# A change to a kernel

A Trainium2 kernel in Tile. Each change is traced through the code before it is run; then its result is given, and at the end why.

## The inputs

From the reference program:

~~~python
D_MODEL = 1024
BATCH = 1
SEQ = 512
DEPTH = 2
CHUNK = 64
SB_HEADS = 4
SB_HEAD_DIM = 64
SB_BLOCK = 128
GDN_HEADS = 4
GDN_HEAD_DIM = 128
GDN_CONV = 4
SC_WIDTH = 256
SC_CONV = 3
D_FF = 2816
PLE_DIM = 256
LN_EPS = 1e-5
NORM_EPS = 1e-6
ALPHA = (2 * DEPTH) ** 0.25
BETA = (8 * DEPTH) ** -0.25
SB_WIDTH = SB_HEADS * SB_HEAD_DIM
GDN_WIDTH = GDN_HEADS * GDN_HEAD_DIM
MIX_WIDTH = SB_WIDTH + GDN_WIDTH + SC_WIDTH
OFF_SB = 3 * SB_WIDTH
OFF_GDN_QKV = OFF_SB + 3 * GDN_WIDTH
OFF_GDN_Z = OFF_GDN_QKV + GDN_WIDTH
OFF_GDN_A = OFF_GDN_Z + GDN_HEADS
OFF_GDN_B = OFF_GDN_A + GDN_HEADS
IN_COLS = OFF_GDN_B + 3 * SC_WIDTH
kernel_name = 'hybrid_streaming_encoder_block'
_drawn_inputs = setup_inputs
def setup_inputs(seed: int = 0) -> dict:
    key = jax.random.key(seed)
    ks = jax.random.split(key, 16)
    def nrm(k, shape, scale):
        return scale * jax.random.normal(k, shape, jnp.float32)
    dt = jnp.exp(jax.random.uniform(ks[9], (DEPTH, GDN_HEADS), jnp.float32,
                                    math.log(1e-3), math.log(1e-1)))
    return {
        'x': nrm(ks[0], (BATCH, SEQ, D_MODEL), 1.0),
        'p': nrm(ks[1], (DEPTH, BATCH, SEQ, PLE_DIM), 1.0),
        'ln_g': 1.0 + nrm(ks[2], (DEPTH, 4, D_MODEL), 0.02),
        'ln_b': nrm(ks[3], (DEPTH, 4, D_MODEL), 0.02),
        'ffn_w_in': nrm(ks[4], (DEPTH, 2, D_MODEL, 2 * D_FF), D_MODEL ** -0.5),
        'ffn_w_out': nrm(ks[5], (DEPTH, 2, D_FF, D_MODEL), BETA * D_FF ** -0.5),
        'mix_w_in': nrm(ks[6], (DEPTH, D_MODEL, IN_COLS), D_MODEL ** -0.5),
        'gdn_conv_w': nrm(ks[7], (DEPTH, GDN_CONV, 3 * GDN_WIDTH), GDN_CONV ** -0.5),
        'gdn_a_log': jnp.log(jax.random.uniform(ks[8], (DEPTH, GDN_HEADS), jnp.float32, 1.0, 16.0)),
        'gdn_dt_bias': jnp.log(jnp.expm1(dt)),
        'gdn_norm_w': 1.0 + nrm(ks[10], (DEPTH, GDN_HEAD_DIM), 0.02),
        'sc_conv_w': nrm(ks[11], (DEPTH, SC_CONV, SC_WIDTH), SC_CONV ** -0.5),
        'mix_w_out': nrm(ks[12], (DEPTH, MIX_WIDTH, D_MODEL), BETA * MIX_WIDTH ** -0.5),
        'ple_w_proj': nrm(ks[13], (DEPTH, PLE_DIM, D_MODEL), BETA * PLE_DIM ** -0.5),
        'ple_w_gate': nrm(ks[14], (DEPTH, D_MODEL, D_MODEL), D_MODEL ** -0.5),
        'ple_b_gate': nrm(ks[15], (DEPTH, D_MODEL), 0.02),
    }
def setup_inputs(seed=0):
    import zlib
    import numpy as np
    out = dict(_drawn_inputs(seed))
    spreads = {}
    factors = {'gdn_norm_w': 8.0, 'ple_b_gate': 8.0}
    for name, (base, spread) in spreads.items():
        noise = np.random.default_rng([zlib.crc32(name.encode()), seed]).standard_normal(out[name].shape)
        drawn = base * np.exp(spread * noise) if base else spread * noise
        out[name] = __import__('jax').numpy.asarray(drawn.astype(out[name].dtype))
    for name, factor in factors.items():
        out[name] = (out[name] * factor).astype(out[name].dtype)
    return out
~~~

## The kernel

This version passes the check below.

~~~python
import math
from contextlib import ExitStack
import concourse.bass as bass
import concourse.tile as tile
from concourse import mybir
from concourse.masks import make_identity
from concourse._compat import with_exitstack
F16 = mybir.dt.float16
F32 = mybir.dt.float32
BF16 = mybir.dt.bfloat16
AF = mybir.ActivationFunctionType
ALU = mybir.AluOpType
PSUM = bass.MemoryType.PSUM
NOSYNC = mybir.DependencyInfo(mybir.DependencyClass.NoSync, mybir.DependencyReason.SCHED_ONLY)
P = 128
D = 1024
KD = D // P
S = 512
NT = S // P
DFF = 2816
MF = DFF // P
DEPTH = 2
ALPHA = (2 * DEPTH) ** 0.25
LN_EPS = 1e-5
NORM_EPS = 1e-6
WS = 256.0
IWS = 1.0 / WS
class Block:
    def __init__(self, ctx, tc, ins, out):
        self.tc, self.nc, self.ins, self.out = tc, tc.nc, ins, out
        nc = self.nc
        pool = lambda name, **k: ctx.enter_context(tc.tile_pool(name=name, **k))
        self.const = pool("const", bufs=1)
        self.act = pool("act", bufs=1)
        self.rawp = pool("rawp", bufs=2)
        self.w1 = pool("w1", bufs=5)
        self.w2 = pool("w2", bufs=4)
        self.tmp = pool("tmp", bufs=6)
        self.small = pool("small", bufs=4)
        self.dram = pool("dram", bufs=2, space=bass.MemoryType.DRAM)
        self.psa = pool("psa", bufs=3, space=PSUM)
        self.psb = pool("psb", bufs=5, space=PSUM)
        self.pending = []
        self.constants()
    def bank(self, name, shape=(P, 512)):
        return self.psb.tile(list(shape), F32, name=name, tag="psb")
    def acc(self, name):
        return self.psa.tile([P, 512], F32, name=name, tag="psa")
    def t2(self, name, shape=(P, 512), dt=F32):
        return self.tmp.tile(list(shape), dt, name=name, tag="t2")
    def constants(self):
        nc, const = self.nc, self.const
        self.ident = const.tile([P, P], F32, name="ident")
        make_identity(nc, self.ident)
        self.mhalf = const.tile([P, 16], F32, name="mhalf")
        nc.gpsimd.memset(self.mhalf, -0.5)
        self.ones = const.tile([P, P], F32, name="ones")
        nc.gpsimd.memset(self.ones, 1.0)
        def select(t, pattern, op, base, mult, fill=0.0):
            nc.gpsimd.affine_select(
                t, t, pattern=pattern, compare_op=op, fill=fill, base=base, channel_multiplier=mult
            )
        self.uin = const.tile([P, 2, 64], F32, name="uin")
        nc.gpsimd.memset(self.uin, 1.0)
        select(self.uin, [[64, 2], [1, 64]], ALU.is_ge, 0, -1)
        select(self.uin, [[-64, 2], [0, 64]], ALU.is_ge, 0, 1)
        self.lst = const.tile([P, 2, 64], F32, name="lst")
        nc.gpsimd.memset(self.lst, 1.0)
        select(self.lst, [[-64, 2], [-1, 64]], ALU.is_gt, 0, 1)
        select(self.lst, [[64, 2], [0, 64]], ALU.is_ge, 63, -1)
        self.usw = const.tile([P, 2, 64], F32, name="usw")
        nc.vector.tensor_copy(self.usw[:, 0], self.uin[:, 1])
        nc.vector.tensor_copy(self.usw[:, 1], self.uin[:, 0])
        self.sel = const.tile([P, 2, P], F32, name="sel")
        nc.gpsimd.memset(self.sel, 0.0)
        for c in range(2):
            nc.gpsimd.memset(self.sel[64 * c : 64 * c + 64, c], 1.0)
        self.m1 = const.tile([P, 64], F32, name="m1")
        nc.vector.tensor_tensor(self.m1, self.uin[:, 0], self.uin[:, 1], op=ALU.add)
        self.m2 = const.tile([P, 64], F32, name="m2")
        nc.vector.tensor_tensor(self.m2, self.lst[:, 0], self.lst[:, 1], op=ALU.add)
        big = self.t2("masks", (P, 2, 4, 16))
        self.mask16 = const.tile([P, 64], F32, name="mask16")
        self.mask32 = const.tile([P, 64], F32, name="mask32")
        nc.gpsimd.memset(big, 1.0)
        select(big, [[-64, 2], [-16, 4], [0, 16]], ALU.is_ge, -16, 1)
        select(big, [[64, 2], [16, 4], [0, 16]], ALU.is_ge, 31, -1)
        nc.gpsimd.memset(big[:, :, 1::2], 0.0)
        nc.vector.tensor_tensor(
            self.mask16.rearrange("p (a b) -> p a b", b=16), big[:, 0], big[:, 1], op=ALU.add
        )
        big = self.t2("masks", (P, 2, 64))
        nc.gpsimd.memset(big, 1.0)
        select(big, [[-64, 2], [0, 64]], ALU.is_ge, -32, 1)
        select(big, [[64, 2], [0, 64]], ALU.is_ge, 63, -1)
        nc.gpsimd.memset(big[:, :, 32:], 0.0)
        nc.vector.tensor_tensor(self.mask32, big[:, 0], big[:, 1], op=ALU.add)
        self.id16 = const.tile([P, 16, 16], F32, name="id16")
        nc.gpsimd.memset(self.id16, 0.0)
        select(self.id16, [[1, 16], [-1, 16]], ALU.not_equal, 0, 0, fill=1.0)
        self.later = const.tile([P, P], BF16, name="later")
        nc.gpsimd.memset(self.later, 0.0)
        select(self.later, [[1, P]], ALU.is_gt, 0, -1, fill=-1e30)
        self.identb = const.tile([P, P], BF16, name="identb")
        nc.vector.tensor_copy(self.identb, self.ident)
        self.ntri = const.tile([P, P], F16, name="ntri")
        nc.gpsimd.memset(self.ntri, -1.0)
        select(self.ntri, [[-1, P]], ALU.is_ge, 0, 1)
        self.nones = const.tile([P, P], F16, name="nones")
        nc.gpsimd.memset(self.nones, -1.0)
    def split(self, w, raw):
        nc = self.nc
        for c in range(2):
            cs = slice(c * 1024, (c + 1) * 1024)
            nc.scalar.activation(w[:, 0, cs], raw[:, cs], AF.Copy, scale=WS)
            nc.vector.scalar_tensor_tensor(
                w[:, 1, cs], raw[:, cs], WS, w[:, 0, cs], op0=ALU.mult, op1=ALU.subtract
            )
    def load_cols(self, src, c0, pool=None):
        raw = self.rawp.tile([P, 2048], F32, name="raw", tag="raw")
        self.nc.sync.dma_start(
            raw.rearrange("p (k f) -> p k f", k=KD),
            src[:, c0 : c0 + 256].rearrange("(k p) f -> p k f", p=P),
        )
        w = (pool or self.w1).tile([P, 2, 2048], F16, name="w", tag="w")
        self.split(w, raw)
        return w.rearrange("p h (k f) -> p h k f", k=KD)
    def load_rows(self, src, k, pool=None):
        raw = self.rawp.tile([P, 2048], F32, name="raw", tag="raw")
        self.nc.sync.dma_start(
            raw.rearrange("p (k f) -> p k f", k=2),
            src[k * P : (k + 2) * P, :].rearrange("(k p) f -> p k f", p=P),
        )
        w = (pool or self.w2).tile([P, 2, 2048], F16, name="w", tag="w")
        self.split(w, raw)
        return w.rearrange("p h (k f) -> p h k f", k=2)
    def ln_consts(self, i, j, pool, tag=None, **k):
        g = pool.tile([P, D], F32, name="ln_gb", tag=tag or "ln_gb", **k)
        b = pool.tile([P, D], F32, name="ln_bb", tag=tag or "ln_bb", **k)
        self.nc.sync.dma_start(g, self.ins["ln_g"][i, j : j + 1, :].to_broadcast([P, D]))
        self.nc.sync.dma_start(b, self.ins["ln_b"][i, j : j + 1, :].to_broadcast([P, D]))
        return g, b
    def layer_norm(self, t, y, gb, last=False):
        nc = self.nc
        g, b = gb
        st = self.small.tile([P, 2, 6], F32, name="st")
        for h in range(2):
            nc.vector.bn_stats(st[:, h], y[:, h * 512 : (h + 1) * 512])
        mv = self.small.tile([P, 2], F32, name="mv")
        nc.vector.bn_aggr(mv, st.rearrange("p a b -> p (a b)"))
        rs = self.small.tile([P, 2], F32, name="rs")
        nc.vector.tensor_scalar(rs[:, 0:1], mv[:, 1:2], LN_EPS / ALPHA**2, None, op0=ALU.add)
        nc.gpsimd.tensor_tensor(rs[:, 1:2], rs[:, 0:1], self.mhalf[:, 0:1], op=ALU.pow)
        nc.vector.scalar_tensor_tensor(
            rs[:, 0:1], mv[:, 0:1], -1.0, rs[:, 1:2], op0=ALU.mult, op1=ALU.mult
        )
        for h in range(2):
            yh = y[:, h * 512 : (h + 1) * 512]
            nc.scalar.activation(yh, yh, AF.Identity, bias=rs[:, 0:1], scale=rs[:, 1:2])
            nc.vector.tensor_tensor(yh, yh, g[:, h * 512 : (h + 1) * 512], op=ALU.mult)
            nc.vector.tensor_tensor(yh, yh, b[:, h * 512 : (h + 1) * 512], op=ALU.add)
            if last:
                nc.sync.dma_start(
                    self.out[t * P : (t + 1) * P, h * 512 : (h + 1) * 512], yh
                )
            else:
                self.pending.append((self.xT, t, y, h))
    def flush(self):
        for p in self.pending:
            self.to_T(*p)
        self.pending = []
    def to_T(self, xT, t, y, h):
        nc = self.nc
        ps = self.bank("ps_t", (P, 4, P))
        for k in range(4):
            c = h * 512 + k * P
            nc.tensor.transpose(ps[:, k], y[:, c : c + P], self.ident)
        hi = xT[:, 0, 4 * h : 4 * h + 4, t * P : (t + 1) * P]
        lo = xT[:, 1, 4 * h : 4 * h + 4, t * P : (t + 1) * P]
        nc.scalar.activation(hi, ps, AF.Copy)
        nc.vector.tensor_tensor(lo, ps, hi, op=ALU.subtract)
    def mm3(self, ps, a, b, first, last):
        nc = self.nc
        nc.tensor.matmul(ps, a[0], b[0], start=first, stop=False)
        nc.tensor.matmul(ps, a[0], b[1], start=False, stop=False)
        nc.tensor.matmul(ps, a[1], b[0], start=False, stop=last)
    def ffn(self, i, f, j, last=False):
        nc = self.nc
        w_in, w_out = self.ins["ffn_w_in"][i, f], self.ins["ffn_w_out"][i, f]
        xT, x = self.xT, self.x
        self.xT = self.act.tile([P, 2, KD, S], F16, name="xT", tag="xT", bufs=2)
        groups = [(0, 8), (8, 16), (16, MF)]
        with self.tc.tile_pool(name="ffn", bufs=2, reuse_waits="tile") as pool:
            for gi, (m0, m1) in enumerate(groups):
                if gi == 1:
                    gb = self.ln_consts(i, j, pool, bufs=1)
                hT = pool.tile([P, 2, 8, S], F16, name="hT")
                for mp in range(m0, m1, 2):
                    ring = self.w2 if mp < 4 else self.w1
                    wg = self.load_cols(w_in, mp * P, ring)
                    wu = self.load_cols(w_in, DFF + mp * P, ring)
                    def project(ps, w, m, a, b):
                        for k in range(KD):
                            self.mm3(
                                ps[:, a:b],
                                [w[:, h, k, (m - mp) * P : (m - mp + 1) * P] for h in range(2)],
                                [xT[:, h, k, a:b] for h in range(2)], k == 0, k == KD - 1,
                            )
                    ahead = []
                    if mp == 0:
                        ahead = [(self.acc(n), w, m) for n, w, m in
                                 (("pg", wg, 0), ("pu", wu, 0), ("pg", wg, 1))]
                        for args in ahead:
                            project(*args, 0, 384)
                        self.flush()
                        for args in ahead:
                            project(*args, 384, 512)
                    for m in (mp, mp + 1):
                        ps = []
                        for name, w in (("pg", wg), ("pu", wu)):
                            if ahead:
                                ps.append(ahead.pop(0)[0])
                            else:
                                ps.append(self.acc(name))
                                project(ps[-1], w, m, 0, 512)
                        sg = self.t2("sg")
                        self.ffn_end = nc.scalar.activation(sg, ps[0], AF.Silu, scale=IWS)
                        nc.vector.scalar_tensor_tensor(
                            sg, ps[1], IWS, sg, op0=ALU.mult, op1=ALU.mult
                        )
                        hi, lo = hT[:, 0, m - m0], hT[:, 1, m - m0]
                        nc.scalar.activation(hi, sg, AF.Copy)
                        nc.vector.tensor_tensor(lo, sg, hi, op=ALU.subtract)
                wo = [self.load_rows(w_out, k) for k in range(m0, m1, 2)]
                for t in range(NT):
                    self.out_proj(t, hT, wo, m1 - m0, 0.5 * IWS / ALPHA)
                    self.flush()
                    if gi == len(groups) - 1:
                        self.layer_norm(t, x[:, t], gb, last)
    def out_proj(self, t, aT, wo, n, scale):
        for h in range(2):
            po = self.acc("po")
            for m in range(n):
                self.mm3(
                    po,
                    [aT[:, q, m, t * P : (t + 1) * P] for q in range(2)],
                    [wo[m // 2][:, q, m % 2, h * 512 : (h + 1) * 512] for q in range(2)],
                    m == 0,
                    m == n - 1,
                )
            xs = self.x[:, t, h * 512 : (h + 1) * 512]
            self.nc.vector.scalar_tensor_tensor(xs, po, scale, xs, op0=ALU.mult, op1=ALU.add)
    def ple(self, i, j, last=False):
        nc, ins, x, xT = self.nc, self.ins, self.x, self.xT
        self.xT = self.act.tile([P, 2, KD, S], F16, name="xT", tag="xT", bufs=2)
        with self.tc.tile_pool(name="ple", bufs=1, reuse_waits="tile") as pool:
            pr = [self.t2("pr", (P, 2, 256)) for _ in range(2)]
            for h in range(2):
                nc.sync.dma_start(
                    pr[h], ins["p"][i, 0, 256 * h : 256 * h + 256].rearrange("(t p) e -> p t e", p=P)
                )
            wg = [self.load_rows(ins["ple_w_gate"][i], k, self.w1) for k in range(0, KD, 2)]
            wp = self.load_rows(ins["ple_w_proj"][i], 0, self.w1)
            bg = pool.tile([P, D], F32, name="bg")
            nc.sync.dma_start(bg, ins["ple_b_gate"][i : i + 1, :].to_broadcast([P, D]))
            gb = self.ln_consts(i, j, pool)
            pT = pool.tile([P, 2, 2, S], F16, name="pT")
            for t in range(NT):
                ts = slice(t * P, (t + 1) * P)
                pgs = [self.acc("pgate") for _ in range(2)]
                for h in range(2):
                    hs = slice(h * 512, (h + 1) * 512)
                    for m in range(KD):
                        self.mm3(
                            pgs[h], [xT[:, q, m, ts] for q in range(2)],
                            [wg[m // 2][:, q, m % 2, hs] for q in range(2)], m == 0, m == KD - 1,
                        )
                if t == 0:
                    for c in range(2):
                        ps = self.bank("ps_p", (P, NT, P))
                        for tt in range(NT):
                            nc.tensor.transpose(
                                ps[:, tt], pr[tt // 2][:, tt % 2, c * P : (c + 1) * P], self.ident
                            )
                        hi = pT[:, 0, c].rearrange("p (t q) -> p t q", t=NT)
                        nc.scalar.activation(hi, ps, AF.Copy)
                        nc.vector.tensor_tensor(
                            pT[:, 1, c].rearrange("p (t q) -> p t q", t=NT), ps, hi,
                            op=ALU.subtract,
                        )
                self.flush()
                for h in range(2):
                    hs = slice(h * 512, (h + 1) * 512)
                    gt = self.t2("gate")
                    nc.vector.scalar_tensor_tensor(
                        gt, pgs[h], IWS, bg[:, hs], op0=ALU.mult, op1=ALU.add
                    )
                    nc.scalar.activation(gt, gt, AF.Sigmoid)
                    pp = self.acc("pp")
                    for m in range(2):
                        self.mm3(
                            pp, [pT[:, q, m, ts] for q in range(2)],
                            [wp[:, q, m, hs] for q in range(2)], m == 0, m == 1,
                        )
                    nc.vector.scalar_tensor_tensor(
                        gt, pp, IWS / ALPHA, gt, op0=ALU.mult, op1=ALU.mult
                    )
                    nc.vector.tensor_tensor(x[:, t, hs], x[:, t, hs], gt, op=ALU.add)
                self.layer_norm(t, x[:, t], gb, last)
    def mix(self, i, j, last=False):
        with self.tc.tile_pool(name="mix", bufs=1, reuse_waits="tile") as pool:
            self.mix_body(i, j, last, pool)
    def after(self, later, earlier):
        self.tc.add_manual_dep(later.ins, earlier.ins.name, NOSYNC, reason="activation tables")
    def silu(self, out, a, scale=1.0):
        self.after(self.nc.scalar.activation(out, a, AF.Silu, scale=scale), self.sb_end)
    def proj_T(self, w, xT, c, name):
        ps = self.acc(name)
        for k in range(KD):
            self.mm3(
                ps, [w[:, h, k, c * P : (c + 1) * P] for h in range(2)],
                [xT[:, h, k] for h in range(2)], k == 0, k == KD - 1,
            )
        return ps
    def mix_body(self, i, j, last, pool):
        nc, ins, xT, x = self.nc, self.ins, self.xT, self.x
        sm = self.small
        w_in = ins["mix_w_in"][i]
        H, C, G16 = 4, 64, NT * 4
        OFF_Q, OFF_K, OFF_V, OFF_Z, OFF_AB, OFF_SC = 768, 1280, 1792, 2304, 2816, 2824
        rows = sm.tile([55, P], F32, name="rows", bufs=1)
        nc.sync.dma_start(rows[0:48], ins["gdn_conv_w"][i].rearrange("t (c p) -> (t c) p", p=P))
        nc.sync.dma_start(rows[48:54], ins["sc_conv_w"][i].rearrange("t (c p) -> (t c) p", p=P))
        nc.sync.dma_start(rows[54:55], ins["gdn_norm_w"][i : i + 1, :])
        hd = sm.tile([P, 2, H], F32, name="hd", bufs=1)
        nc.sync.dma_start(hd[:, 0], ins["gdn_a_log"][i : i + 1, :].to_broadcast([P, H]))
        nc.sync.dma_start(hd[:, 1], ins["gdn_dt_bias"][i : i + 1, :].to_broadcast([P, H]))
        rab = sm.tile([P, KD, 8], F32, name="rab", bufs=1)
        nc.sync.dma_start(rab, w_in[:, OFF_AB : OFF_AB + 8].rearrange("(k p) f -> p k f", p=P))
        wab = sm.tile([P, 2, KD, 8], F16, name="wab", bufs=1)
        nc.scalar.activation(wab[:, 0], rab, AF.Copy, scale=WS)
        nc.vector.scalar_tensor_tensor(
            wab[:, 1], rab, WS, wab[:, 0], op0=ALU.mult, op1=ALU.subtract
        )
        wsv = self.load_cols(w_in, 512)
        ps = self.bank("ps_rows", (P, 64))
        nc.tensor.transpose(ps[:, :55], rows, self.ident[:55, :55])
        cw = pool.tile([P, 64], F32, name="cw")
        nc.vector.tensor_scalar(cw[:, 0:48], ps[:, 0:48], IWS, None, op0=ALU.mult)
        nc.vector.tensor_copy(cw[:, 48:55], ps[:, 48:55])
        nega = pool.tile([P, H], F32, name="nega")
        tables = nc.scalar.preload_act_table_set("natural_log_exp_and_others")
        self.after(tables, self.ffn_end)
        self.after(nc.scalar.activation(nega, hd[:, 0], AF.Exp), tables)
        nc.vector.tensor_scalar(nega, nega, -1.0, None, op0=ALU.mult)
        sbv = pool.tile([P, NT, 256], F32, name="sbv")
        ab = pool.tile([P, NT, 8], F32, name="ab")
        for t in range(NT):
            if t == 3:
                self.flush()
            ts = slice(t * P, (t + 1) * P)
            pab = self.bank("pab", (P, 8))
            for k in range(KD):
                self.mm3(pab, [xT[:, h, k, ts] for h in range(2)],
                         [wab[:, h, k] for h in range(2)], k == 0, k == KD - 1)
            nc.vector.tensor_scalar(ab[:, t], pab, IWS, None, op0=ALU.mult)
            pv = self.acc("pv")
            for k in range(KD):
                self.mm3(pv[:, :256], [xT[:, h, k, ts] for h in range(2)],
                         [wsv[:, h, k] for h in range(2)], k == 0, k == KD - 1)
            nc.scalar.activation(sbv[:, t], pv[:, :256], AF.Copy, scale=IWS)
        g = pool.tile([P, NT, H], F32, name="g")
        beta = pool.tile([P, NT, H], F32, name="beta")
        sp = sm.tile([P, NT, H], F32, name="spa")
        nc.vector.tensor_tensor(
            g, ab[:, :, 0:4], hd[:, 1:2].to_broadcast([P, NT, H]), op=ALU.add
        )
        nc.scalar.activation(sp, g, AF.Abs)
        nc.scalar.activation(sp, sp, AF.Exp, scale=-1.0)
        nc.scalar.activation(sp, sp, AF.Ln, bias=1.0)
        nc.vector.scalar_tensor_tensor(g, g, 0.0, sp, op0=ALU.max, op1=ALU.add)
        nc.vector.tensor_tensor(
            g, g, nega.rearrange("p (a h) -> p a h", a=1).to_broadcast([P, NT, H]), op=ALU.mult
        )
        nc.scalar.activation(beta, ab[:, :, 4:8], AF.Exp, scale=-1.0)
        nc.vector.tensor_scalar(beta, beta, 1.0, None, op0=ALU.add)
        nc.vector.reciprocal(beta, beta)
        g16 = g.rearrange("p t h -> p (t h)")
        b16 = beta.rearrange("p t h -> p (t h)")
        pe = self.bank("pe", (P, 5, G16))
        nc.tensor.matmul(pe[:, 0], self.uin, g16, start=True, stop=True)
        nc.tensor.matmul(pe[:, 1], self.usw, g16, start=True, stop=True)
        nc.tensor.matmul(pe[:, 2], self.lst, g16, start=True, stop=True)
        for c in range(2):
            nc.tensor.matmul(pe[:, 3 + c], self.sel[:, c], g16, start=True, stop=True)
        eg = pool.tile([P, 5, G16], F32, name="eg")
        nc.scalar.activation(eg, pe, AF.Exp)
        E = pool.tile([P, G16, C], F32, name="E")
        ET = pool.tile([P, G16, C], F32, name="ET")
        for dst, tri, m in ((E, self.uin, self.m2), (ET, self.lst, self.m1)):
            gm = [self.t2("gm", (P, 8, C)) for _ in range(2)]
            for a in range(2):
                a8 = slice(8 * a, 8 * a + 8)
                nc.vector.tensor_tensor(
                    gm[a], g16[:, a8].rearrange("p (a b) -> p a b", b=1).to_broadcast([P, 8, C]),
                    m.rearrange("p (a b) -> p a b", a=1).to_broadcast([P, 8, C]), op=ALU.mult,
                )
                pl = self.bank("pl", (P, 8, C))
                nc.tensor.matmul(pl, tri, gm[a], start=True, stop=True)
                nc.scalar.activation(dst[:, a8], pl, AF.Exp)
                nc.vector.tensor_tensor(
                    dst[:, a8], dst[:, a8],
                    m.rearrange("p (a b) -> p a b", a=1).to_broadcast([P, 8, C]), op=ALU.mult,
                )
        sbq = pool.tile([P, 2, S], F32, name="sbq", tag="m4", bufs=2)
        sbk = pool.tile([P, 2, S], F32, name="sbk", tag="m4", bufs=2)
        for dst, c0, sc in ((sbq, 0, 0.125 * IWS), (sbk, 256, IWS)):
            w = self.load_cols(w_in, c0)
            for e in range(2):
                nc.scalar.activation(dst[:, e], self.proj_T(w, xT, e, "psb"), AF.Copy, scale=sc)
        mT = self.act.tile([P, 2, KD, S], F16, name="mT", tag="xT", bufs=2)
        hlb = pool.tile([P, 4, 2, 512], F16, name="hl", tag="tu")
        pav, hls = [None] * 2, [[None] * NT for _ in range(H)]
        for n_u, (h, kts) in enumerate(((0, (2, 3)), (0, (1,)), (1, (2, 3)), (0, (0,)), (1, (1,)), (2, (2, 3)),
                       (1, (0,)), (2, (1,)), (3, (2, 3)), (2, (0,)), (3, (1,)), (3, (0,)))):
            hp, e = divmod(h, 2)
            es = slice(64 * e, 64 * e + 64)
            off = {k: 256 * (k == 3) for k in kts}
            n = 512 if kts == (0,) else 384
            zb = self.bank("zb")[:, :n]
            zt = {k: zb[:, off[k] : off[k] + S - k * P] for k in kts}
            for k in kts:
                nc.tensor.matmul(
                    zt[k], sbk[es, hp, k * P : (k + 1) * P], sbq[es, hp, k * P :],
                    start=k == kts[0], stop=False, skip_group_check=True,
                )
                nc.tensor.matmul(
                    zt[k][:, :P], self.identb, self.later, start=False, stop=False,
                    skip_group_check=True,
                )
            l = self.t2("sp")[:, :n]
            nc.vector.tensor_scalar(l, zb, 40.0, None, op0=ALU.min)
            nc.scalar.activation(l, l, AF.Exp)
            nc.scalar.activation(l, l, AF.Ln, bias=1.0)
            nc.vector.tensor_tensor(l, zb, l, op=ALU.max)
            pair = hlb[:, n_u % 4]
            nc.scalar.activation(pair[:, 0, :n], l, AF.Copy)
            nc.vector.tensor_tensor(pair[:, 1, :n], l, pair[:, 0, :n], op=ALU.subtract)
            for k in kts:
                hls[h][k] = pair[:, :, off[k] : off[k] + S - k * P]
            for k in reversed(kts):
                for k2 in range(NT - 1, k - 1, -1):
                    lhs = self.ntri if k2 == k else self.nones
                    for q in range(2):
                        nc.tensor.matmul(
                            zt[k][:, (k2 - k) * P :], lhs, hls[h][k2][:, q], start=False,
                            stop=k2 == k and q == 1, skip_group_check=True,
                        )
            at = self.t2("att")[:, :n]
            self.sb_end = nc.scalar.activation(at, zb, AF.Exp)
            if e == 0 and kts[0] == 2:
                pav[hp] = self.bank("pav")
            for k in kts:
                a0 = at[:, off[k] : off[k] + S - k * P]
                nc.tensor.matmul(
                    pav[hp][es, k * P :], sbv[:, k, 64 * h : 64 * h + 64], a0,
                    start=k == 2, stop=k == 0, skip_group_check=True,
                )
            if e == 1 and kts == (0,):
                nc.scalar.activation(mT[:, 0, hp], pav[hp], AF.Copy)
                nc.vector.tensor_tensor(mT[:, 1, hp], pav[hp], mT[:, 0, hp], op=ALU.subtract)
        kq2 = [
            self.w2.tile([P, 2, NT, 4, C], F32, name="kq", tag="w") for _ in range(2)
        ]
        kq = [kq2[h // 2][:, h % 2] for h in range(H)]
        bv = self.w2.tile([P, NT, H, P], F32, name="bv", tag="w")
        kdec = self.w2.tile([P, NT, H, P], F32, name="kdec", tag="w")
        ssk = pool.tile([P, NT, H], F32, name="ssk")
        rk = pool.tile([P, 4, NT, H], F32, name="rk")
        def conv(ps, c):
            a = pool.tile([P, S], F32, name="conv", tag="cv", bufs=8)
            w = lambda tap: cw[:, tap * 12 + c : tap * 12 + c + 1]
            nc.scalar.activation(a, ps, AF.Copy, scale=w(3))
            for tap in (2, 1, 0):
                d = 3 - tap
                nc.vector.scalar_tensor_tensor(
                    a[:, d:], ps[:, : S - d], w(tap), a[:, d:], op0=ALU.mult, op1=ALU.add
                )
            return a
        def bc(cols, n=P):
            m = cols.shape[-1]
            return cols.rearrange("p (m a) -> p m a", a=1).to_broadcast([P, m, n])
        for hp in range(2):
            w = self.load_cols(w_in, OFF_K + 256 * hp)
            for e in range(2):
                h = 2 * hp + e
                a = conv(self.proj_T(w, xT, e, "pk"), 4 + h)
                self.silu(a, a)
                nc.vector.tensor_copy(
                    kq[h][:, :, 0::3, :], a.rearrange("p (t s c) -> p t s c", t=NT, s=2)
                )
                pt = self.bank("pkt", (P, NT, P))
                for t in range(NT):
                    nc.tensor.transpose(pt[:, t], a[:, t * P : (t + 1) * P], self.ident)
                sq = self.t2("sq", (P, NT, P))
                nc.scalar.activation(sq, pt, AF.Square)
                nc.vector.tensor_reduce(
                    ssk[:, :, h], sq, axis=mybir.AxisListType.X, op=ALU.add
                )
                nc.vector.tensor_tensor(
                    kdec[:, :, h], pt, bc(eg[:, 2].rearrange("p (t h) -> p t h", h=H)[:, :, h]),
                    op=ALU.mult,
                )
        nc.vector.tensor_scalar(ssk, ssk, NORM_EPS, None, op0=ALU.add)
        nc.gpsimd.tensor_tensor(
            rk[:, 0], ssk, self.mhalf.rearrange("p (t h) -> p t h", h=H), op=ALU.pow
        )
        nc.vector.tensor_tensor(rk[:, 1], rk[:, 0], beta, op=ALU.mult)
        nc.vector.scalar_tensor_tensor(
            rk[:, 2], rk[:, 0], -1.0, rk[:, 1], op0=ALU.mult, op1=ALU.mult
        )
        nc.vector.tensor_tensor(
            rk[:, 3], rk[:, 2], eg[:, 0].rearrange("p (t h) -> p t h", h=H), op=ALU.mult
        )
        cneg = rk[:, 3].rearrange("p t h -> p (t h)")
        nb2 = rk[:, 2].rearrange("p t h -> p (t h)")
        M = E
        for a in range(2):
            a8 = slice(8 * a, 8 * a + 8)
            pm = self.bank("pm", (P, 2, H, C))
            for t in range(2):
                for h in range(H):
                    for c in range(2):
                        ks = kq[h][:, 2 * a + t, 3 * c]
                        nc.tensor.matmul(
                            pm[64 * c : 64 * c + 64, t, h], ks, ks, start=True, stop=True
                        )
            nc.vector.tensor_tensor(M[:, a8], M[:, a8], bc(nb2[:, a8], C), op=ALU.mult)
            nc.vector.tensor_tensor(
                M[:, a8], M[:, a8], pm.rearrange("p t h c -> p (t h) c"), op=ALU.mult
            )
        dm = self.dram.tile([8, 16, 16, 16], F32, name="dm")
        for b in range(8):
            nc.sync.dma_start(
                dm[b].rearrange("g r j -> r g j"),
                M[16 * b : 16 * b + 16, :, 16 * (b % 4) : 16 * (b % 4) + 16],
            )
        mb = self.t2("mb", (P, 16, 16))
        nc.sync.dma_start(mb, dm.rearrange("b g r j -> (b g) r j"))
        X = pool.tile([P, 2, 16, 16], F32, name="X")
        pr = self.t2("prod", (P, 16, 16))
        nc.vector.tensor_copy(X[:, 0], self.id16)
        for r in range(1, 16):
            nc.vector.tensor_tensor(
                pr[:, :r, :r], mb[:, r : r + 1, :r].to_broadcast([P, r, r]),
                X[:, 0, :r, :r].rearrange("p j c -> p c j"), op=ALU.mult,
            )
            nc.vector.tensor_reduce(
                X[:, 0, r, :r], pr[:, :r, :r], axis=mybir.AxisListType.X, op=ALU.add
            )
        nc.vector.tensor_copy(X[:, 1], X[:, 0].rearrange("p i j -> p j i"))
        dx = self.dram.tile([8, 2, 16, 16, 16], F32, name="dx")
        for u in range(2):
            nc.sync.dma_start(dx[:, u].rearrange("b g r j -> b g (r j)"), X[:, u])
        TU = pool.tile([P, 2, G16, C], F32, name="TU", tag="tu")
        nc.gpsimd.memset(TU, 0.0)
        for b in range(8):
            nc.sync.dma_start(
                TU[16 * b : 16 * b + 16, :, :, 16 * (b % 4) : 16 * (b % 4) + 16].rearrange(
                    "r u g j -> r (u g) j"
                ),
                dx[b].rearrange("u g r j -> r (u g) j"),
            )
        T, U = ([TU[:, u, 8 * a : 8 * a + 8] for a in range(2)] for u in range(2))
        Ms = pool.tile([P, G16, C], F32, name="Ms", tag="m4", bufs=2)
        nc.gpsimd.tensor_tensor(
            Ms, M, self.mask16.rearrange("p (a b) -> p a b", a=1).to_broadcast([P, G16, C]),
            op=ALU.mult,
        )
        nc.gpsimd.tensor_tensor(
            M, M, self.mask32.rearrange("p (a b) -> p a b", a=1).to_broadcast([P, G16, C]),
            op=ALU.mult,
        )
        def blocks(lhs, rhs, name):
            ps = self.bank(name, (P, 8, C))
            for n in range(8):
                for c in range(2):
                    cs = slice(64 * c, 64 * c + 64)
                    nc.tensor.matmul(
                        ps[cs, n], lhs[cs, n], rhs[cs, n], start=True, stop=True
                    )
            return ps
        Q = pool.tile([P, G16, C], F32, name="Q", tag="m4", bufs=2)
        for step, Mx in enumerate((Ms, M)):
            for a in range(2):
                a8 = slice(8 * a, 8 * a + 8)
                nc.scalar.activation(Q[:, a8], blocks(Mx[:, a8], U[a], "pq"), AF.Copy)
                pu = blocks(T[a], Q[:, a8], "pu")
                if step == 0:
                    pt = blocks(Q[:, a8], T[a], "ptt")
                nc.vector.tensor_tensor(U[a], U[a], pu, op=ALU.add)
                if step == 0:
                    nc.vector.tensor_tensor(T[a], T[a], pt, op=ALU.add)
        for hp in range(2):
            w = self.load_cols(w_in, OFF_V + 256 * hp)
            for e in range(2):
                h = 2 * hp + e
                a = conv(self.proj_T(w, xT, e, "pvv"), 8 + h)
                self.silu(a, a)
                pt = self.bank("pvt", (P, NT, P))
                for t in range(NT):
                    nc.tensor.transpose(pt[:, t], a[:, t * P : (t + 1) * P], self.ident)
                nc.vector.tensor_tensor(bv[:, :, h], pt, bc(rk[:, 1, :, h]), op=ALU.mult)
        pss = self.bank("pss", (P, H, NT))
        for hp in range(2):
            w = self.load_cols(w_in, OFF_Q + 256 * hp)
            for e in range(2):
                h = 2 * hp + e
                a = conv(self.proj_T(w, xT, e, "pqq"), h)
                self.silu(kq[h][:, :, 1:3, :], a.rearrange("p (t s c) -> p t s c", t=NT, s=2))
                sq = self.t2("sqq", (P, NT, 2, C))
                for s in range(2):
                    nc.scalar.activation(sq[:, :, s], kq[h][:, :, 2 - s], AF.Square)
                for t in range(NT):
                    nc.tensor.matmul(
                        pss[:, h, t : t + 1], sq[:, t], self.ones[:, 0:1], start=True, stop=True
                    )
        rq = pool.tile([P, 2, H, NT], F32, name="rq")
        nc.vector.tensor_scalar(rq[:, 1], pss, NORM_EPS, None, op0=ALU.add)
        nc.gpsimd.tensor_tensor(
            rq[:, 0], rq[:, 1], self.mhalf.rearrange("p (t h) -> p t h", h=H), op=ALU.pow
        )
        nc.vector.tensor_tensor(rq[:, 1], rq[:, 0], rq[:, 0], op=ALU.mult)
        QK = ET
        for a in range(2):
            a8 = slice(8 * a, 8 * a + 8)
            pm = self.bank("pqk", (P, 2, H, C))
            for t in range(2):
                for h in range(H):
                    for c in range(2):
                        nc.tensor.matmul(
                            pm[64 * c : 64 * c + 64, t, h], kq[h][:, 2 * a + t, 3 * c],
                            kq[h][:, 2 * a + t, 1 + c], start=True, stop=True,
                        )
            nc.vector.tensor_tensor(
                QK[:, a8], QK[:, a8], pm.rearrange("p t h c -> p (t h) c"), op=ALU.mult
            )
        zT = self.w1.tile([P, H, S], F32, name="zT", tag="w")
        for hp in range(2):
            w = self.load_cols(w_in, OFF_Z + 256 * hp)
            for e in range(2):
                self.silu(zT[:, 2 * hp + e], self.proj_T(w, xT, e, "pz"), scale=IWS)
        St = None
        for t in range(NT):
            o = pool.tile(list((P, H, P)), F32, name="o", tag="cv", bufs=8)
            scan_first = self.tc.high_priority(offset=2000)
            scan_first.__enter__()
            for c in range(2):
                hs, os_ = slice(64 * c, 64 * c + 64), slice(64 - 64 * c, 128 - 64 * c)
                first, final = t == 0 and c == 0, t == NT - 1 and c == 1
                if not first:
                    pks = self.bank("pks", (P, H, P))
                    r2 = pool.tile(list((P, H, P)), F32, name="r2", tag="cv", bufs=8)
                    for h in range(H):
                        nc.tensor.matmul(
                            pks[:, h], kq[h][:, t, 2 * c : 2 * c + 2], St[:, h], start=True, stop=True
                        )
                        nc.vector.scalar_tensor_tensor(
                            r2[hs, h], pks[hs, h], cneg[hs, 4 * t + h : 4 * t + h + 1],
                            bv[hs, t, h], op0=ALU.mult, op1=ALU.add,
                        )
                        nc.scalar.activation(
                            o[os_, h], pks[os_, h], AF.Copy,
                            scale=eg[os_, 1, 4 * t + h : 4 * t + h + 1],
                        )
                else:
                    r2 = bv[:, t]
                pvn = self.bank("pvn", (P, H, P))
                vn = pool.tile(list((P, H, P)), F32, name="vn", tag="cv", bufs=8)
                for h in range(H):
                    nc.tensor.matmul(
                        pvn[hs, h], U[t // 2][hs, 4 * (t % 2) + h], r2[hs, h], start=True, stop=True
                    )
                    nc.scalar.activation(vn[hs, h], pvn[hs, h], AF.Copy)
                if not final:
                    pst = self.bank("pst", (P, H, P))
                    Sn = pool.tile([P, H, P], F32, name="St", tag="St", bufs=2)
                    for h in range(H):
                        nc.tensor.matmul(
                            pst[:, h], kdec[hs, t, h], vn[hs, h], start=True, stop=True
                        )
                        if first:
                            nc.vector.tensor_copy(Sn[:, h], pst[:, h])
                        else:
                            nc.vector.scalar_tensor_tensor(
                                Sn[:, h], St[:, h], eg[:, 3 + c, 4 * t + h : 4 * t + h + 1],
                                pst[:, h], op0=ALU.mult, op1=ALU.add,
                            )
                    St = Sn
                po = self.bank("po_g", (P, H, P))
                for h in range(H):
                    nc.tensor.matmul(
                        po[os_, h], QK[hs, 4 * t + h], vn[hs, h], start=True, stop=True
                    )
                if first:
                    nc.vector.tensor_copy(o[os_], po[os_])
                else:
                    nc.vector.tensor_tensor(o[os_], o[os_], po[os_], op=ALU.add)
            scan_first.__exit__(None, None, None)
            norm_next = self.tc.high_priority(offset=400)
            norm_next.__enter__()
            sq = pool.tile(list((P, H, P)), F32, name="sqo", tag="cv", bufs=8)
            nc.scalar.activation(sq, o, AF.Square)
            ss = sm.tile([P, 2, H], F32, name="sso")
            nc.vector.tensor_reduce(ss[:, 0], sq, axis=mybir.AxisListType.X, op=ALU.add)
            nc.vector.tensor_tensor(ss[:, 0], ss[:, 0], rq[:, 1, :, t], op=ALU.mult)
            nc.vector.tensor_scalar(
                ss[:, 0], ss[:, 0], 1.0 / (P * P), NORM_EPS, op0=ALU.mult, op1=ALU.add
            )
            nc.gpsimd.tensor_tensor(ss[:, 1], ss[:, 0], self.mhalf[:, :H], op=ALU.pow)
            nc.vector.scalar_tensor_tensor(
                ss[:, 1], ss[:, 1], P**-0.5, rq[:, 0, :, t], op0=ALU.mult, op1=ALU.mult
            )
            nc.vector.tensor_tensor(o, o, bc(ss[:, 1]), op=ALU.mult)
            pt = self.bank("pot", (P, H, 2, C))
            for h in range(H):
                nc.tensor.transpose(pt[:, h], o[:, h], self.ident)
            om = pool.tile(list((P, H, 2, C)), F32, name="om", tag="cv", bufs=8)
            for c in range(2):
                nc.vector.scalar_tensor_tensor(
                    om[:, :, c], pt[:, :, 1 - c], cw[:, 54:55],
                    zT[:, :, t * P + 64 * c : t * P + 64 * c + 64], op0=ALU.mult, op1=ALU.mult,
                )
            hi, lo = (mT[:, q, 2:6, t * P : (t + 1) * P] for q in range(2))
            omf = om.rearrange("p h c k -> p h (c k)")
            nc.scalar.activation(hi, omf, AF.Copy)
            nc.vector.tensor_tensor(lo, omf, hi, op=ALU.subtract)
            norm_next.__exit__(None, None, None)
        wh, wc, wb = (self.load_cols(w_in, OFF_SC + c) for c in (512, 256, 0))
        for c in range(2):
            hb = self.t2("hb")
            nc.scalar.activation(hb, self.proj_T(wh, xT, c, "psh"), AF.Copy, scale=IWS)
            nc.vector.scalar_tensor_tensor(
                hb, self.proj_T(wc, xT, c, "psc"), IWS, hb, op0=ALU.mult, op1=ALU.mult
            )
            a = self.t2("sca")
            w = lambda tap: cw[:, 48 + 2 * tap + c : 49 + 2 * tap + c]
            nc.vector.tensor_scalar(a, hb, w(2), None, op0=ALU.mult)
            for tap in (1, 0):
                d = 2 - tap
                nc.vector.scalar_tensor_tensor(
                    a[:, d:], hb[:, : S - d], w(tap), a[:, d:], op0=ALU.mult, op1=ALU.add
                )
            nc.vector.scalar_tensor_tensor(
                a, self.proj_T(wb, xT, c, "psbb"), IWS, a, op0=ALU.mult, op1=ALU.mult
            )
            nc.scalar.activation(mT[:, 0, 6 + c], a, AF.Copy)
            nc.vector.tensor_tensor(mT[:, 1, 6 + c], a, mT[:, 0, 6 + c], op=ALU.subtract)
        gb = self.ln_consts(i, j, pool, tag="m4", bufs=2)
        wo = [self.load_rows(ins["mix_w_out"][i], k, self.w1) for k in range(0, KD, 2)]
        self.xT = self.act.tile([P, 2, KD, S], F16, name="xT", tag="xT", bufs=2)
        for t in range(NT):
            self.out_proj(t, mT, wo, KD, IWS / ALPHA)
            self.flush()
            self.layer_norm(t, x[:, t], gb, last)
    def load_x(self):
        self.xT = self.act.tile([P, 2, KD, S], F16, name="xT", tag="xT", bufs=2)
        self.x = self.act.tile([P, NT, D], F32, name="x_tok")
        for t in range(NT):
            self.nc.sync.dma_start(self.x[:, t], self.ins["x"][0, t * P : (t + 1) * P, :])
            for h in range(2):
                self.to_T(self.xT, t, self.x[:, t], h)
@with_exitstack
def encoder_block(ctx: ExitStack, tc: tile.TileContext, ins, out, stages="fmfp", layers=range(DEPTH)):
    k = Block(ctx, tc, ins, out)
    k.load_x()
    n = [(i, s) for i in layers for s in enumerate(stages)]
    for i, (j, s) in n:
        last = (i, (j, s)) == n[-1]
        if s == "f":
            k.ffn(i, 0 if j == 0 else 1, j, last)
        elif s == "m":
            k.mix(i, j, last)
        elif s == "p":
            k.ple(i, j, last)
_INS = ["x", "p", "ln_g", "ln_b", "ffn_w_in", "ffn_w_out", "mix_w_in", "gdn_conv_w", "gdn_a_log",
        "gdn_dt_bias", "gdn_norm_w", "sc_conv_w", "mix_w_out", "ple_w_proj", "ple_w_gate", "ple_b_gate"]
def kernel(**inputs):
    import numpy as np
    import concourse.bacc as bacc
    from concourse.bass_utils import run_bass_kernel_spmd
    nc = bacc.Bacc("TRN2", target_bir_lowering=False, num_devices=1)
    arrays, aps = {}, {}
    for name in _INS:
        a = np.ascontiguousarray(inputs[name])
        arrays[f"in_{name}"] = a
        aps[name] = nc.dram_tensor(f"in_{name}", a.shape, mybir.dt.from_np(a.dtype), kind="ExternalInput").ap()
    out = nc.dram_tensor("out_0", (S, D), F32, kind="ExternalOutput").ap()
    with tile.TileContext(nc) as tc:
        encoder_block(tc, aps, out)
    r = run_bass_kernel_spmd(nc, [arrays], core_ids=[0])
    return r.results[0]["out_0"].reshape(1, S, D)
~~~

## The check

Each version is built for the chip and then run in the instruction-level simulator with its race detector on. The run must end, and the outputs must be finite and agree with the reference within bounds. A version can fail by a data race, a semaphore race, a deadlock, NaN or inf, wrong values, a read of memory that it has not written, or a refusal by the build. The simulator fills memory that was never written with NaN and refuses most reads of bytes that still belong to an earlier tile. Tile gives a tile its slot at its first write; tiles of one tag take their slots in the order in which the code first writes them, while other ready work may be reordered; a deadlock over slots is found when the kernel is built. The race detector takes semaphore waits and drains, with what follows from them, as order. Queue order serves between TensorE's matmuls and transposes, except in the row-tile case below; on another engine it does not order a compute instruction's write after an earlier compute instruction's read, whatever the distance. It also counts as data races, when nothing orders them, two engines on one PSUM bank and 32-partition quadrant, reads included; two matmuls from different row tiles of one tiling mode into one bank and quadrant; and two Pool instructions in which different Q7 cores both read or both write the same 16 partitions, the cores being counted from each operand's start partition. A wait on an engine's compute instruction covers its earlier compute instructions. Most reads of SBUF or PSUM bytes last written under another tensor's name are refused, padding included.

## Change 1, to the kernel above

~~~diff
--- before.py
+++ after.py
@@ -109,13 +109,12 @@
         self.nones = const.tile([P, P], F16, name="nones")
         nc.gpsimd.memset(self.nones, -1.0)
     def split(self, w, raw):
-        nc = self.nc
         for c in range(2):
             cs = slice(c * 1024, (c + 1) * 1024)
-            nc.scalar.activation(w[:, 0, cs], raw[:, cs], AF.Copy, scale=WS)
-            nc.vector.scalar_tensor_tensor(
-                w[:, 1, cs], raw[:, cs], WS, w[:, 0, cs], op0=ALU.mult, op1=ALU.subtract
-            )
+            self.split_part(w[:, 0, cs], w[:, 1, cs], raw[:, cs])
+    def split_part(self, hi, lo, raw):
+        self.nc.scalar.activation(hi, raw, AF.Copy, scale=WS)
+        self.nc.vector.scalar_tensor_tensor(lo, raw, WS, hi, op0=ALU.mult, op1=ALU.subtract)
     def load_cols(self, src, c0, pool=None):
         raw = self.rawp.tile([P, 2048], F32, name="raw", tag="raw")
         self.nc.sync.dma_start(
@@ -197,8 +196,11 @@
                 hT = pool.tile([P, 2, 8, S], F16, name="hT")
                 for mp in range(m0, m1, 2):
                     ring = self.w2 if mp < 4 else self.w1
-                    wg = self.load_cols(w_in, mp * P, ring)
-                    wu = self.load_cols(w_in, DFF + mp * P, ring)
+                    if self.start:
+                        wg, wu = self.load_start(w_in)
+                    else:
+                        wg = self.load_cols(w_in, mp * P, ring)
+                        wu = self.load_cols(w_in, DFF + mp * P, ring)
                     def project(ps, w, m, a, b):
                         for k in range(KD):
                             self.mm3(
@@ -766,10 +768,29 @@
     def load_x(self):
         self.xT = self.act.tile([P, 2, KD, S], F16, name="xT", tag="xT", bufs=2)
         self.x = self.act.tile([P, NT, D], F32, name="x_tok")
-        for t in range(NT):
-            self.nc.sync.dma_start(self.x[:, t], self.ins["x"][0, t * P : (t + 1) * P, :])
-            for h in range(2):
-                self.to_T(self.xT, t, self.x[:, t], h)
+        self.start = True
+        for t in range(NT - 1):
+            self.load_tile(t)
+        self.flush()
+    def load_tile(self, t):
+        self.nc.sync.dma_start(self.x[:, t], self.ins["x"][0, t * P : (t + 1) * P, :])
+        self.pending += [(self.xT, t, self.x[:, t], h) for h in range(2)]
+    def load_start(self, w_in):
+        self.start = False
+        raws = [self.rawp.tile([P, KD, 256], F32, name="raw", tag="raw") for _ in range(2)]
+        ws = [self.w2.tile([P, 2, KD, 256], F16, name="w", tag="w") for _ in range(2)]
+        for c in range(2):
+            cs = slice(c * P, (c + 1) * P)
+            for raw, w, c0 in zip(raws, ws, (0, DFF)):
+                self.nc.sync.dma_start(
+                    raw[:, :, cs],
+                    w_in[:, c0 + c * P : c0 + (c + 1) * P].rearrange("(k p) f -> p k f", p=P),
+                )
+                for k in (slice(0, 4), slice(4, 8)):
+                    self.split_part(w[:, 0, k, cs], w[:, 1, k, cs], raw[:, k, cs])
+            if c == 0:
+                self.load_tile(NT - 1)
+        return ws
 @with_exitstack
 def encoder_block(ctx: ExitStack, tc: tile.TileContext, ins, out, stages="fmfp", layers=range(DEPTH)):
     k = Block(ctx, tc, ins, out)
~~~

### Trace

1. The diff, hunk by hunk.
- Hunk 1: the two instructions of `split` move into `split_part(hi, lo, raw)`, with the same slices `cs`.
- Hunk 2: in `ffn`, while `self.start` is set, `wg, wu` come from `load_start`. This touches tags "raw" (`rawp`, 2 slots) and "w" (`w2`, 4 slots).
- Hunk 3a: `load_x` loads x tiles 0..2 only, queues their transposes in `self.pending` and flushes. This touches `x_tok`, tag "xT" and tag "psb".
- Hunk 3b: `load_start` loads and splits the first gate and up weights in 128-column halves, and calls `load_tile(3)` after half c=0.

2. Hunk 1. Does the extraction alter an operand? `activation(hi, raw, AF.Copy, scale=WS)` has hi = `w[:, 0, cs]`. `scalar_tensor_tensor(lo, raw, WS, hi, mult, subtract)` has lo = `w[:, 1, cs]`. Both match the removed lines argument for argument.

3. The flag. Is `self.start` defined and consumed once? `encoder_block` calls `k.load_x()`, which sets it True. The first stage of "fmfp" is `ffn(0, 0, 0)`. At gi=0, mp=0, `load_start` begins with `self.start = False`. The trips mp=2..20 and the three later `ffn` calls take the old branch.

4. Which xT do the queued entries hold? `ffn` begins with `xT, x = self.xT, self.x` and then rebinds `self.xT` to a new tile. Call the tile from `load_x` A and the new one B.
- In `load_x`, `load_tile(t)` for t=0,1,2 runs while `self.xT` is A. The flush writes A[:, :, 0:8, 0:384].
- `load_start` is called inside `ffn`, after the rebinding. Its `load_tile(3)` executes `self.pending += [(self.xT, t, ...)]` with `self.xT` equal to B.
- So the two entries for t=3 name B, while the local `xT` read by `project` is A.

5. The mp=0 trip by hand.
- `project(*args, 0, 384)` runs for (pg, wg, 0), (pu, wu, 0), (pg, wg, 1). It reads `xT[:, h, k, 0:384]` of A for k=0..7 and h=0,1. All of that was written in step 4.
- `self.flush()` calls `to_T(B, 3, x[:, 3], h)`. It writes B[:, 0:2, 0:4, 384:512] for h=0 and B[:, 0:2, 4:8, 384:512] for h=1.
- `project(*args, 384, 512)` then issues `matmul(ps[:, 384:512], wg[:, 0, 0, 0:128], A[:, 0, 0, 384:512], start=True)`.

Who writes A[:, :, :, 384:512] before this read? `to_T` is the only writer of an xT tile. A appears only in the six entries for t=0..2. No later entry names A, because `layer_norm` appends `self.xT`, which is B. In the passing version the loop `for t in range(NT)` in `load_x` wrote this range at t=3. That trip is gone and its replacement targets the other tile. A is the first tile in its "xT" slot, and `act` is a top-level pool, so these bytes were never written by anything. The moving operand of that matmul is unwritten SBUF, on every schedule.

6. What follows from that read? The check names two behaviours. Most reads of bytes belonging to an earlier tile or another tensor's name are refused. Memory that was never written is filled with NaN.
- No earlier tile owned these bytes, so the refusal for stale tiles has nothing to attach to. The NaN fill applies.
- The F16 NaN operand gives NaN in pg and pu columns 384:512 for m=0 and m=1, and for m=2..21 through `project(ps[-1], w, m, 0, 512)`.
- From there it passes through Silu into `sg`, then `hT[..., 384:512]`, and `out_proj(3, ...)` adds it into `x[:, 3]`.
- x tile 3 stays NaN through every layer norm and reaches `out[384:512]`.
- The check also lists "a read of memory that it has not written" as a failure of its own. The read in step 5 comes before any NaN result exists. Whether the simulator stops at the read or carries the fill onward is not settled by the printed lines, and the Trainium skill does not say.

7. Does the early write of B deadlock the "xT" slots? The tag has `bufs=2`. A holds slot 0, and B now takes slot 1 at the mp=0 flush instead of after the first layer norm; slot 1 is free.
- B is rewritten for t=0..2 by the flushes in the gi=2 loop. It is rewritten for t=3 at `if t == 3: self.flush()` in `mix_body`, a second write that Tile orders after the first.
- `mT` then needs A's slot. A's last readers are the projections of `ffn`, all earlier in the code.
- First writes run A, B, mT as before, so no cycle forms.

8. Slots in `load_start`.
- Tag "raw": both tiles are live together and the pool has 2 slots. Each tile is 8×256×4 = 8192 bytes, equal to [P, 2048] F32. They are released after the c=1 splits, which need only the c=1 DMAs. Those DMAs write into slots already held. The mp=2 `load_cols` waits for those releases and nothing in `load_start` waits on it.
- Tag "w" in `w2`: 2×8×256×2 = 8192 bytes each, two tiles at mp=0 and two at mp=2, 4 in total, as with `ring = self.w2 if mp < 4`.
- No tag grows, so no space sum is needed.

9. Coverage and indices of the weights.
- c=0: gate columns 0:128 go to `raw[:, :, 0:128]`, and up columns 2816:2944 go to the second raw tile.
- c=1: gate columns 128:256 and up columns 2944:3072 go to `[:, :, 128:256]`.
- These match `load_cols(w_in, 0)` and `load_cols(w_in, DFF)`.
- The splits cover k 0:4 and 4:8 in both halves, so every element of `w[:, h, k, 0:256]` is written. `project` indexes `w[:, h, k, (m - mp) * P : ...]` on the same 4-D shape.

10. Legality of the new operands. The DMA is F32 to F32 on the sync queue with 512-byte contiguous runs, 128 partitions outermost, and no cast. The split operands are [128, 4, 128] SBUF views that all start at partition 0, so the two SBUF inputs of the VectorE instruction share a quadrant. ScalarE writes `hi` and VectorE reads it; both are tracked tile accesses, and Tile places the wait.

11. PSUM. Six `ps_t` tiles in `load_x` rotate through 5 "psb" banks, and each is freed after its copy and subtract. At the mp=0 flush three "psa" banks hold the `ahead` accumulators and two "psb" banks serve the transposes, so the pools are disjoint. The `start=True` on columns 384:512 clears only written-bits. The groups on 0:384 are complete by then, so their data stands.

12. Weighing. Steps 2, 3 and 7 to 11 close. One fault is certain on every schedule: tile 3's transposes go to B, and A[:, :, :, 384:512] is read with no writer. The build has no slot cycle or illegal operand to stop on. The first event is the matmul's read of never-written SBUF, and NaN in `out[384:512]` is its consequence if the run continues. The forecast is failure by the unwritten read, with NaN as the close alternative.

Verdict before the run: it reads memory that it has not written, or goes out of bounds (chance of passing: 2 in 100).

### Result

The version read memory that it had not written, or went out of bounds.

~~~text
RuntimeError: Attempt to read data for sbuf tensor xT_143 (id: 24) accessed memory that's uninitialized
~~~

## Trying a fix

Steps 4 and 5 found this fault: `xT_143` in the message is likely the tile step 4 calls A, whose columns 384:512 have no writer. The queued entries for t=3 must carry A; passing `ffn`'s local `xT` supplies it without moving the rebinding that `layer_norm` needs.

~~~diff
--- before.py
+++ after.py
@@ -198,5 +198,5 @@
                     ring = self.w2 if mp < 4 else self.w1
                     if self.start:
-                        wg, wu = self.load_start(w_in)
+                        wg, wu = self.load_start(w_in, xT)
                     else:
                         wg = self.load_cols(w_in, mp * P, ring)
@@ -771,10 +771,10 @@
         self.start = True
         for t in range(NT - 1):
-            self.load_tile(t)
+            self.load_tile(t, self.xT)
         self.flush()
-    def load_tile(self, t):
+    def load_tile(self, t, xT):
         self.nc.sync.dma_start(self.x[:, t], self.ins["x"][0, t * P : (t + 1) * P, :])
-        self.pending += [(self.xT, t, self.x[:, t], h) for h in range(2)]
-    def load_start(self, w_in):
+        self.pending += [(xT, t, self.x[:, t], h) for h in range(2)]
+    def load_start(self, w_in, xT):
         self.start = False
         raws = [self.rawp.tile([P, KD, 256], F32, name="raw", tag="raw") for _ in range(2)]
@@ -790,5 +790,5 @@
                     self.split_part(w[:, 0, k, cs], w[:, 1, k, cs], raw[:, k, cs])
             if c == 0:
-                self.load_tile(NT - 1)
+                self.load_tile(NT - 1, xT)
         return ws
 @with_exitstack
~~~

The flush at mp=0 now writes columns 384:512 of A before the second `project` pass reads them. B is again first written in the gi=2 loop, so the order A, B, mT holds. No tile, slot or byte is added. The remaining risk is a fault in the 128-column halves of `load_start` that the first one hid; their indices and slots check out, so a pass is likely. Chance of passing: 93 in 100.

The patched version passed the check.

The pass confirms that the tile-3 transposes reach A before `project(*args, 384, 512)` reads it, and that the first-write order holds; the patched version was not run on a chip. It cures the fault and gives up nothing of the change. The 128-column halves of `load_start` and `split_part` passed with it, but no run tested either alone. The code shows no other place to mend.

## Why change 1 failed

The rule that decides the case is that most reads of never-written SBUF stop the run; that this one did comes from the message. The message names no instruction; the reader is likely one of the matmuls of `project(*args, 384, 512)`.

The rebinding of `self.xT` and this `project` call also stand in the kernel before the change. There, `for t in range(NT)` in `load_x` filled all four token tiles before `ffn` began.

By the code, a chip would be harmed too: leftover SBUF bytes would replace tokens 384 to 511 in the first `ffn` projections (not run).

The trace in hindsight. The forecast was right, and steps 4 and 5 decided it.

Step 6 follows "The NaN fill applies." to NaN in `out[384:512]`. The simulator refused the read as uninitialized and stopped, so that path was never reached; the fill itself is not in conflict with the refusal. This settles the doubt left open in steps 6 and 12. Step 7 is wrong in one word: it says B is "rewritten" for t=0..2, but the flushes in the gi=2 loop are the first writes of those columns, and in the failing version only t=3 is written twice.

The byte counts and column ranges of steps 8 and 9 recount correctly. The patched version keeps those loads and splits and passed, which agrees with steps 8 to 10 for the simulator. No second fault showed.

To carry over. When a change moves a deferred write to a later point in the code, check which tile an attribute such as `self.xT` names at the new call site. Then confirm that every column range read through the old local name still has a writer.
